# A change to a kernel

A Trainium2 kernel in raw Bass. Each change is traced through the code before it is run; then its result is given, and at the end why.

## The inputs

From the reference program:

~~~python
D_MODEL = 1024
BATCH = 1
SEQ = 256
DEPTH = 1
SC_WIDTH = D_MODEL // 4
SC_GROUPS = 4
SC_KERNEL = 3
SB_HEAD_DIM = 64
SB_HEADS = (D_MODEL // 4) // SB_HEAD_DIM
SB_WIDTH = SB_HEADS * SB_HEAD_DIM
SB_BLOCK = 128
SSM_INNER = D_MODEL // 2
SSM_HEAD_DIM = 64
SSM_HEADS = SSM_INNER // SSM_HEAD_DIM
SSM_GROUPS = 2
SSM_STATE = 64
SSM_CONV = 4
SSM_CHUNK = 256
SSM_CONV_DIM = SSM_INNER + 2 * SSM_GROUPS * SSM_STATE
N_BRANCH = 3
FFN_HIDDEN = -(-8 * D_MODEL // (3 * 256)) * 256
NORM_EPS = 1e-6
N_MOD = 6
PROJ_SIZES = (SC_WIDTH, SC_WIDTH, SC_WIDTH,
              SB_WIDTH, SB_WIDTH, SB_WIDTH,
              SSM_INNER, SSM_CONV_DIM, SSM_HEADS,
              D_MODEL, D_MODEL, D_MODEL)
IN_PROJ = sum(PROJ_SIZES)
MIX_WIDTH = D_MODEL
ATTN_WIDTH = MIX_WIDTH // 2
POOL_WIDTH = MIX_WIDTH - ATTN_WIDTH
N_HEADS = 8
HEAD_DIM = ATTN_WIDTH // N_HEADS
DILATED_BRANCHES = ((128, 1), (512, 4), (2048, 16))
MAX_SPAN = 2048
Q_BLOCK = 128
POOL_WINDOWS = (2, 4, 8, 16)
def setup_inputs(seed=0):
    out = dict(first_inputs(seed))
    for name, value in second_inputs(seed + 1).items():
        if name != "x":
            out[name + "_2"] = value
    return out
def setup_inputs(seed=0):
    import zlib
    import numpy as np
    out = dict(_drawn_inputs(seed))
    spreads = {}
    factors = {'ssm_conv_b': 8.0,
     'ssm_d': 6.394,
     'ssm_norm_w': 4.662,
     'b_ada_2': 5.412,
     'norm1_g_2': 5.341,
     'pool_scale_2': 3.599,
     'norm2_g_2': 3.697}
    for name, (base, spread) in spreads.items():
        noise = np.random.default_rng([zlib.crc32(name.encode()), seed]).standard_normal(out[name].shape)
        drawn = base * np.exp(spread * noise) if base else spread * noise
        out[name] = __import__('jax').numpy.asarray(drawn.astype(out[name].dtype))
    for name, factor in factors.items():
        out[name] = (out[name] * factor).astype(out[name].dtype)
    return out
~~~

## The kernel

This version passes the check below. Parts that the changes do not touch are left out, as marked.

~~~python
from contextlib import ExitStack
import numpy as np
import concourse.bass as bass
from concourse import mybir
ALU = mybir.AluOpType
ACT = mybir.ActivationFunctionType
F32 = mybir.dt.float32
F32R = mybir.dt.float32r
U32 = mybir.dt.uint32
X = mybir.AxisListType.X
P = 128
D = 1024
T = 256
NT = T // P
KC = D // P
UNIT = 2048
RING = 3
# ... lines 18 to 20 left out
TOPK = 16
# ... lines 22 to 30 left out
ORDER = [("xbc", j) for j in range(3)] + [("sc", j) for j in range(3)] + [("qk", 0), ("qk", 1), ("v", 0)]
# ... lines 32 to 39 left out
AT = {name: n for n, name in enumerate(ORDER)}
UNITS = len(ORDER)
# ... lines 42 to 51 stand in the diff
    if n < LATE_AT:
        return n - EARLY_ROWS
# ... lines 54 to 62 left out
    last = EXPERTS_EACH - FEW
# ... lines 64 to 76 left out
SMALL_N = _at
def build(nc, stream, mod_w, small, x, band, final_g, experts, out):
# ... lines 79 to 85 stand in the diff
        def rounded(name, host, at, *dims):
            t = nc.alloc_sbuf_tensor_at(name, [P, int(np.prod(dims))], F32R, offset=start[host] + 4 * at)
            return cut(t, 0, *dims)
        def cut(t, at, *dims):
            n = int(np.prod(dims))
            v = t[:, at:at + n]
            if len(dims) == 2:
                return v.rearrange("p (a b) -> p a b", a=dims[0])
            if len(dims) == 3:
                return v.rearrange("p (a b c) -> p a b c", a=dims[0], b=dims[1])
            return v
        ring = sb("ring", RING * UNIT)
        mod_ring = sb("mod_ring", 2 * UNIT)
        gate_area = sb("gate_area", 24 * T)
# ... lines 100 to 104 left out
        xn = sb("xn", NT * D)[:, :].rearrange("p (t d) -> p t d", t=NT)
        hT_flat = sb("hT", KC * T)
        hT = hT_flat[:, :].rearrange("p (k t) -> p k t", k=KC)
        mT_flat = sb("mT", KC * T)
        mT = mT_flat[:, :].rearrange("p (k t) -> p k t", k=KC)
        diag = sb("diag", D)
        gate_row = sb("gate_row", D)
        spare = sb("spare", UNIT)
# ... lines 113 to 115 left out
        cols = sb("cols", 64)
        stat = sb("stat", 64)
        dtb = sb("dtb", 192)
        ps = ctx.enter_context(nc.psum_tensor("ps", [P, 8, 512], F32))
        BM, BX = 2, 7
        B3 = 3
# ... lines 122 to 124 left out
        slot = [cut(ring, s * UNIT, UNIT) for s in range(RING)]
        gates = cut(gate_area, 0, 24, T)
# ... lines 127 to 147 left out
        sc = cut(areaA, 3090, 6, T)
        cx = cut(areaA, 4626, 2, T + 2)
        ya = cut(areaA, 5142, 2, T)
        qk = cut(areaA, 5654, 4, T)
        v1 = cut(areaA, 6678, NT, T)
        zg = cut(areaA, 7190, 4, T)
        sbl = cut(areaB, 0, 4, 384)
        sba = cut(areaB, 1536, 4, 384)
# ... lines 156 to 163 left out
        hid = cut(areaA, 512, 2, T)
        hid_h, hid_l = rounded("hid_h", "areaA", 1024, 2, T), rounded("hid_l", "areaA", 512, 2, T)
# ... lines 166 to 171 stand in the diff
        band_sb = cut(areaA, 4096, NT, 4, T)
        pooled = cut(areaA, 6144, 4, T)
# ... lines 174 to 200 left out
        w_in = [sem(f"w_in{s}") for s in range(RING)]
        unit_done = sem("unit_done")
# ... lines 203 to 207 left out
        evac = sem("evac")
        diag_ready, row_mm, row_ready = sem("diag_ready"), sem("row_mm"), sem("row_ready")
        dt_mm, dt_lin, dt_exp, dt_one, dt_log, a_exp, a_ready = (
            sem("dt_mm"), sem("dt_lin"), sem("dt_exp"), sem("dt_one"), sem("dt_log"), sem("a_exp"), sem("a_ready"))
        conv_done, xbc_ready = sem("conv_done"), sem("xbc_ready")
        sb_z, sb_log, sb_lk, sb_sum, sb_arg, sb_att, sb_out, sb_y = (
            sem("sb_z"), sem("sb_log"), sem("sb_lk"), sem("sb_sum"), sem("sb_arg"), sem("sb_att"), sem("sb_out"),
# ... lines 215 to 221 left out
        res_done = sem("res_done")
        silu_done, hid_ready, hid_step = sem("silu_done"), sem("hid_ready"), sem("hid_step")
# ... lines 224 to 229 stand in the diff
        at_read = sem("at_read")
        pool_mm, pool_ev, pool_out, pool_y = sem("pool_mm"), sem("pool_ev"), sem("pool_out"), sem("pool_y")
# ... lines 232 to 241 left out
        mod_early_in = [sem(f"mod_early_in{n}") for n in range(MOD_EARLY)]
        mod_summed, mod_used, mod_read = sem("mod_summed"), sem("mod_used"), sem("mod_read")
# ... lines 244 to 246 left out
        class Steps:
# ... lines 248 to 252 left out
            def wait(self, back=0):
                self.eng.wait_ge(self.s, self.n - back)
        block = ctx.enter_context(nc.Block())
        @block.sync
        def _(sp):
            n_c, n_late = SMALL["c2"][1], SMALL["pool_w"][0]
            sp.dma_start(sm[:, 0:n_c], small[:, 0:n_c]).then_inc(c_in, 16)
            def load_pair(j):
                for m in (2 * j, 2 * j + 1):
                    sp.dma_start(mod_place(m), mod_w[m]).then_inc(mod_arrived(m)[0], 16)
            def first_load(s):
                sp.dma_start(slot[s], stream[s]).then_inc(w_in[s], 16)
            load_pair(0)
            sp.dma_start(x_sb, x).then_inc(x_in, 16)
            sp.dma_start(sm[:, n_c:n_late], small[:, n_c:n_late]).then_inc(small_in, 16)
            load_pair(1)
            load_pair(2)
            first_load(0)
# ... lines 271 to 277 stand in the diff
                    sp.wait_ge(lo_pool, RING * i + (s - RING + 1 - SPLIT0))
                else:
                    sp.wait_ge(unit_done, RING * i + (s - RING + 1))
# ... lines 281 to 287 stand in the diff
                load(edge, s, RING * edge + s >= SPLIT0 + RING)
            with sp.Fori(edge + 1, edge2) as i:
                for s in range(RING):
# ... lines 291 to 295 left out
            sp.wait_ge(out_ready, 1)
            sp.dma_start(out[0:P, :], xn[:, 0, :]).then_inc(out_done, 16)
            for b in range(2):
                sp.wait_ge(out_ready, 2 + b)
                sp.dma_start(out[P:2 * P, 512 * b:512 * b + 512], xn[:, 1, 512 * b:512 * b + 512]).then_inc(out_done, 16)
            sp.wait_ge(out_done, 48)
        @block.tensor
        def _(pe):
# ... lines 304 to 310 stand in the diff
                    if m < MOD_EARLY and not columns:
                        at = 8 * (m % 2) + 2 * (m // 2) + b
                        o = ps[:, early_bank(m // 2), at:at + 1]
                    else:
                        o = columns[b] if columns else ps[:, BM, 2 * m + b:2 * m + b + 1]
                    at = T * sum_place(m) + b * P
# ... lines 317 to 319 left out
            def mod_units(*ms):
                for m in ms:
                    pe.wait_ge(mod_summed, m + 1)
                    if m in MOD_READS:
                        pe.wait_ge(mod_read, MOD_EARLY // 2 + MOD_READS.index(m))
                    elif m in (4, 6):
                        pe.wait_ge(mod_read, (1, 3)[m // 2 - 2])
                    mod_sum_over_partitions(m)
            def gemm_T(w, bank, rhs, new=None):
                for b in range(2):
                    for k in range(KC):
                        if new is not None and b == 0:
                            hT_chunk(new, k)
                        at = (b * KC + k) * P
                        last = mm(ps[:, bank, b * T:(b + 1) * T], w[:, at:at + P], rhs[:, k, :],
                                  start=(k == 0), stop=(k == KC - 1))
                return last
# ... lines 337 to 341 left out
            def mm3(o, lhs, rhs, start, stop, **kw):
                mm(o, lhs[1], rhs[0], start=start, stop=False, **kw)
                mm(o, lhs[0], rhs[1], start=False, stop=False, **kw)
                return mm(o, lhs[0], rhs[0], start=False, stop=stop, **kw)
            hT_parts = (hT_h, hT_l)
            def gemm3_T(w, bank, new=None):
                for b in range(2):
                    for k in range(KC):
                        if new is not None and b == 0:
                            hT_chunk(new, k)
                        at = (b * KC + k) * P
# ... lines 353 to 356 left out
            def bank_free():
                n = evacs[0]
                evacs[0] += 1
# ... lines 360 to 368 stand in the diff
                    for k in range(KC):
                        last = nc.tensor.transpose(ps[:, B3 + k // 2, (k % 2) * T + t * P:(k % 2) * T + (t + 1) * P],
                                                   xn[:, t, k * P:(k + 1) * P], c_("ident"))
# ... lines 372 to 392 left out
            def wide(kind, j, lhs, late_first=False):
                w = arrived(kind, j)
                bank = B3 + 2 * (j // 2)
                for t in range(NT):
                    for k in range(4):
                        kk = 4 * (j % 2) + k
                        last = mm(ps[:, bank + t, :], lhs[:, kk, t * P:(t + 1) * P], w[:, 512 * k:512 * k + 512],
                                  start=(kk == (4 if late_first else 0)), stop=(kk == (3 if late_first else KC - 1)),
                                  skip_group_check=late_first)
                last.then_inc(unit_done, 1)
# ... lines 403 to 406 left out
            def xbc_part(j, *ks):
                w = arrived("xbc", j)
                for b in range(2):
                    for k in ks:
                        pe.wait_ge(hT_act, k + 1)
                        at = (b * KC + k) * P
                        last = mm(ps[:, (0, 1, BX)[j], b * T:(b + 1) * T], w[:, at:at + P], hT[:, k, :],
                                  start=(k == 0 and b == 0), stop=(k == KC - 1), skip_group_check=True)
                if KC - 1 in ks:
                    last.then_inc(unit_done, 1)
# ... lines 417 to 423 left out
            mod_units(6, 7)
            xbc_part(2, 2, 3, 4, 5)
# ... lines 426 to 448 stand in the diff
                q, k = qk[r, h // 2, :], qk[r, 2 + h // 2, :]
                if part == 0:
# ... lines 451 to 456 stand in the diff
            last.then_inc(sb_z, 1)
            for j in range(2):
                proj_T("z", j)
            for j in range(12):
                proj_T("gl", j)
                if j == 3:
                    mod_units(*range(8, 12))
                if j == 2:
                    pe.wait_ge(sb_lk, 1)
                    for h in range(4):
                        sb_scores(h, 0, False)
                        mm(ps[:, B3 + h, P:T], c_("ones"), sbl[:, h, T:T + P], start=False, stop=False)
                        mm(ps[:, B3 + h, 0:T], c_("suffix"), sbl[:, h, 0:T], start=False, stop=True)
# ... lines 470 to 481 left out
                if j == 5:
                    pe.wait_ge(a_ready, 1)
                    pe.wait_ge(x_tok_ready, NT)
                    acs = ps[:, BX, 0:16]
# ... lines 486 to 491 stand in the diff
                    pe.wait_ge(evac, 9)
                    for h in range(4):
                        r = slice(64 * (h % 2), 64 * (h % 2) + 64)
                        o = ps[r, BX, (h // 2) * T:(h // 2) * T + T]
                        mm(o, v1[:, 0, 64 * h:64 * h + 64], sba[:, h, 0:T], start=True, stop=True)
                        last = mm(o[:, P:T], v1[:, 1, 64 * h:64 * h + 64], sba[:, h, T:T + P], start=False, stop=True,
                                  skip_group_check=True)
# ... lines 499 to 501 left out
                    for h in range(8):
                        o = ps[:, B3 + h // 2, (h % 2) * T:(h % 2) * T + T]
                        mm(o, a_rep[:, h, :], sm[:, lo:lo + T], start=True, stop=True)
# ... lines 505 to 511 stand in the diff
                        r = slice(64 * g, 64 * g + 64)
                        mm(ps[:, B3 + g, 0:T], xbc[r, 4, 0:P], xbc[r, 5, :], start=True, stop=True)
                        last = mm(ps[:, B3 + g, T:T + P], xbc[r, 4, P:T], xbc[r, 5, P:T], start=True, stop=True)
                    last.then_inc(bc_mm, 1)
                if j == 8:
                    pe.wait_ge(w_ready, 16)
                    for h in range(8):
# ... lines 519 to 522 left out
                        last = mm(o[:, P:T], x_tok[:, 1, 64 * h:64 * h + 64], decay[:, h, T:T + P], start=False, stop=True,
                                  skip_group_check=True)
# ... lines 525 to 536 left out
            for j in range(4):
                if j == 1:
                    pe.wait_ge(yms, 1)
                    pe.wait_ge(evac, 23)
# ... lines 541 to 544 left out
                at = 0
# ... lines 546 to 561 left out
            def down(w, first, final):
                for f in range(2):
                    for t in range(NT):
                        for n in range(2):
                            cols_f = slice(f * D + 512 * n, f * D + 512 * n + 512)
                            last = mm3(ps[:, B3 + 2 * n + t, :],
                                       [v[:, f, t * P:(t + 1) * P] for v in (hid_h, hid_l)],
                                       [v[:, cols_f] for v in w], first and f == 0, final and f == 1,
                                       skip_group_check=True)
# ... lines 571 to 771 left out
        def _(act):
# ... lines 773 to 786 left out
            def hT_part(n):
                for k in range(KC) if n == 0 else (0, 1, 4, 5):
                    act.wait_ge(x_T, KC // 2 * n + k // 2 + 1)
                    src = ps[:, B3 + k // 2, (k % 2) * T:(k % 2) * T + T]
# ... lines 791 to 796 stand in the diff
                act.wait_ge(col_ready, 15)
                for k in range(KC):
# ... lines 799 to 810 stand in the diff
            def half_copy(n, h, half):
                act.wait_ge(row_mm, 2 * n + h + 1)
                A(half, ps[:, BX, :], ACT.Identity).then_inc(row_ready, 1)
# ... lines 814 to 818 left out
            A(cols[:, 48:64], c_("c", 0, 16), ACT.Silu).then_inc(c_silu, 1)
            act.wait_ge(x_in, 16)
            squares(0, [x_sb[:, t, :] for t in range(NT)], [xn[:, t, :] for t in range(NT)])
            square_root(0, 2)
# ... lines 823 to 844 stand in the diff
            step.wait()
# ... lines 846 to 866 stand in the diff
                if j == 6:
# ... lines 868 to 878 left out
            act.wait_ge(unit_done, DONE("wo", 3))
# ... lines 880 to 886 left out
            for f in range(2):
                act.wait_ge(unit_done, DONE("gu", f))
                A(sg[:, f, :], ps[:, f, 0:T], ACT.Silu).then_inc(silu_done, 1)
                split_hi(SPLIT0 + 3 + f)
            with act.Fori(1, PAIRS) as i:
                for f in range(2):
                    act.wait_ge(unit_done, 3 * i + (AT["gu", 2 + f] - 3 + 1))
                    act.wait_ge(hid_ready, 2 * i + (f - 1))
                    A(sg[:, f, :], ps[:, f, 0:T], ACT.Silu).then_inc(silu_done, 1)
# ... lines 896 to 900 left out
            act.wait_ge(unit_done, DONE("dn", PAIRS - 1))
# ... lines 902 to 918 left out
            def att_exp(b):
                act.wait_ge(at_max, b + 1)
                for n in range(4):
                    for t, (lo, hi) in enumerate(((0, P), (P, 384))):
                        A(pnrm[:, n, lo:hi], pexp[:, n, lo:hi], ACT.Exp, scale=0.125,
                          bias=stat[:, 4 * t + n:4 * t + n + 1]).then_inc(at_exp, 1)
# ... lines 925 to 943 left out
            for g in range(4):
                A(mT[:, 4 + g, :], flat_ps[:, g * T:(g + 1) * T], ACT.Identity,
                  scale=c_("pool_scale", g, g + 1)).then_inc(act_step if g < 3 else pool_y, 1)
# ... lines 947 to 982 left out
            def gate_exp(n):
                act.wait_ge(top_v, n + 1)
                v = gate_h[0][:, n, :] if n < 2 else gate_h[(n - 1) % 2]
                A(v, v, ACT.Exp).then_inc(top_exp, 1)
# ... lines 987 to 996 left out
            for g in range(HEADS * GROUPS):
# ... lines 998 to 1004 left out
                if g == HEADS * GROUPS - 2:
                    act.wait_ge(res_done, NT * 3 + 1)
                    A(xn[:, 0, :], x_sb[:, 0, :], ACT.Square, accum_out=stat[:, 16:17]).then_inc(sq_sum, 1)
# ... lines 1008 to 1016 left out
        def _(pool):
            def load_mods(m0, m1):
                with pool.Fori(m0 // 2, m1 // 2) as i:
                    for n in range(2):
                        pool.wait_ge(mod_summed, 2 * i + (n - 1))
                        pool.sem_inc(pool_go, 1)
# ... lines 1023 to 1029 stand in the diff
                pool.dma_start(cut(mod_ring, (m % 2) * UNIT, UNIT),
                               mod_w[bass.ds(i * 2 + m, 1)].rearrange("o p n -> p (o n)")).then_inc(mod_in[m % 2], 16)
            def split_lo(u, i=0):
                s = u % RING
                pool.wait_ge(hi_ready, i * RING + (u - SPLIT0 + 1))
                nc.gpsimd.tensor_tensor(w_lo[s][:, HALF:], slot[s][:, HALF:], w_hi[s][:, HALF:].bitcast(F32),
                                        ALU.subtract).then_inc(lo_pool, 1)
            def hT_split(n):
                for m, k in enumerate((0, 1, 4, 5)):
# ... lines 1039 to 1044 stand in the diff
            split_lo(SPLIT0 + 2)
            split_lo(SPLIT0 + 3)
# ... lines 1047 to 1060 left out
            for n in range(EXPERTS_EACH):
# ... lines 1062 to 1066 left out
                if n == LATE_AT:
                    pool.wait_ge(unit_done, DONE("wq", HEADS - 1))
# ... lines 1069 to 1074 left out
        def _(dve):
# ... lines 1076 to 1096 left out
            def hT_part(n):
                dve.wait_ge(col_ready, (8, 10, 11, 15)[n])
                for k in (2, 3, 6, 7):
                    dve.wait_ge(x_T, KC // 2 * n + k // 2 + 1)
                    src = ps[:, B3 + k // 2, (k % 2) * T:(k % 2) * T + T]
                    scale, bias = (cols[:, c + k:c + k + 1] for c in (16 * n, 16 * n + 8))
# ... lines 1103 to 1129 left out
            def mod_units(m0, m1, between=None):
                for m in range(m0, m1, 2):
                    if m == 0:
                        dve.wait_ge(c_silu, 1)
                    elif m >= 4:
                        dve.wait_ge(mod_used, m - 2 if m < MOD_EARLY else max(MOD_EARLY, m - 6))
                    for n in range(2):
                        dve.wait_ge(*mod_arrived(m + n))
                    vec = cols[:, 48 + 8 * (m // 24):56 + 8 * (m // 24)]
                    for at, ins in enumerate(mod_products([mod_place(m), mod_place(m + 1)], sum_place(m), vec,
                                                          step.wait)):
                        step(ins)
                        if at == 7 and between:
                            between()
            def early_columns(j):
                dve.wait_ge(small_in, 16)
                dve.wait_ge(mod_used, 2 * j + 2)
                here, bias, summed = (v.rearrange("p (g c) -> p g c", g=2)[:, :, 2 * j:2 * j + 2]
                                      for v in (modT[:, 0:16], c_("mod_b", 0, 16), ps[:, early_bank(j), 0:16]))
                V.tensor_tensor(here, summed, bias, ALU.add).then_inc(mod_read, 1)
# ... lines 1150 to 1153 left out
                V.tensor_copy(cols[:, 8 + 2 * j:10 + 2 * j], modT[:, 2 * j:2 * j + 2]).then_inc(col_ready, 1)
            def modulation(m0, m1):
# ... lines 1156 to 1158 left out
                dve.wait_ge(mod_read, MOD_EARLY // 2 + MOD_READS.index(m1))
# ... lines 1160 to 1166 left out
            def residual(n, r, rows):
                dve.wait_ge(row_ready, rows)
                for t in range(NT):
# ... lines 1170 to 1177 left out
                    step.wait()
                    V.tensor_tensor(x_sb[:, t, :], x_sb[:, t, :], xn[:, t, :], ALU.add).then_inc(res_done, 1)
            step(V.memset(xbc_raw[:, :, 0:3], 0.0))
            step(V.memset(cx[:, :, 0:2], 0.0))
            mod_units(0, 2)
            normalise(0, rstd(0, 1))
# ... lines 1184 to 1191 stand in the diff
                            dve.wait_ge(evac, b // 2 + 1)
                        step(V.tensor_scalar(xbc[:, b, :], xbc_raw[:, b, 0:T], w, None, ALU.mult))
                    else:
                        step.wait(5)
                        ins = V.scalar_tensor_tensor(out=xbc[:, b, :], in0=xbc_raw[:, b, k:k + T], scalar=w,
                                                     in1=xbc[:, b, :], op0=ALU.mult, op1=ALU.add)
                        if k < 3:
# ... lines 1199 to 1217 stand in the diff
            step(V.scalar_tensor_tensor(out=dtb[:, 128:144], in0=u, scalar=-1.0, in1=e, op0=ALU.add,
                                        op1=ALU.subtract))
            step(V.reciprocal(dtb[:, 144:160], u))
            step.wait()
# ... lines 1222 to 1224 left out
            dve.wait_ge(dt_lin, 2)
            step(V.tensor_tensor(lin, lin, l, ALU.add))
            step.wait()
            step(V.tensor_tensor(dt, lin, dtb[:, 160:176], ALU.add))
            step.wait()
            dve.wait_ge(a_exp, 1)
            V.scalar_tensor_tensor(out=a.rearrange("p (t h) -> p t h", t=NT),
                                   in0=dt.rearrange("p (t h) -> p t h", t=NT), scalar=-1.0,
# ... lines 1233 to 1238 stand in the diff
            step.wait()
            for k in range(3):
                for b in range(2):
# ... lines 1242 to 1244 left out
                    else:
                        step.wait(1)
                        step(V.scalar_tensor_tensor(out=ya[:, b, :], in0=cx[:, b, k:k + T], scalar=w,
# ... lines 1248 to 1254 stand in the diff
                step(V.scalar_tensor_tensor(out=sbl[:, h, :], in0=ps[:, B3 + h, 0:384], scalar=0.0,
                                            in1=sbl[:, h, :], op0=ALU.max, op1=ALU.add))
            step.wait()
# ... lines 1258 to 1270 stand in the diff
            for h in range(8):
                col = ps[:, B3 + h // 2, (h % 2) * T:(h % 2) * T + T]
                V.scalar_tensor_tensor(out=decay[:, h, 0:T], in0=col, scalar=dtb[:, 176 + h:177 + h],
                                       in1=c_("ssm_bias", 0, T), op0=ALU.subtract, op1=ALU.add).then_inc(dec_arg, 1)
# ... lines 1275 to 1280 stand in the diff
                    dve.wait_ge(dec_exp, h // 4 + 1)
                for t, (lo, hi) in enumerate(((0, T), (T, 384))):
# ... lines 1283 to 1289 stand in the diff
                                            in1=ps[:, B3 + 2 + b // 2, (b % 2) * T:(b % 2) * T + T],
                                            op0=ALU.mult, op1=ALU.add))
            step.wait()
# ... lines 1293 to 1301 stand in the diff
            for b in range(4):
# ... lines 1303 to 1306 left out
            step.wait()
# ... lines 1308 to 1310 left out
            step.wait()
            spread(0, modT[:, 16:24])
# ... lines 1313 to 1319 stand in the diff
                    dve.wait_ge(evac, 23)
                banks = (3, 4, 5) if j % 2 == 0 else (6, 7, 0)
                pr = prod[3 * (j % 2):3 * (j % 2) + 3]
                for n in range(3):
                    step(V.tensor_tensor(pr[n], ps[:, banks[n], :].rearrange("p (b t) -> p b t", b=2),
                                         gates[:, 8 * n + 2 * j:8 * n + 2 * j + 2, :], ALU.mult))
                step.wait()
# ... lines 1327 to 1333 stand in the diff
            dve.wait_ge(res_done, 2)
            normalise(1, rstd(2, 1))
# ... lines 1336 to 1349 left out
            with dve.Fori(1, PAIRS) as i:
                split_lo(SPLIT0 + 5 - 3, i)
                dve.wait_ge(unit_done, 3 * i + (AT["dn", 0] - 3 + 1))
# ... lines 1353 to 1368 left out
            step.wait()
# ... lines 1370 to 1662 left out
    w_in = f["w_in"]
    at = np.cumsum([0, 768, 256, 256, 256, 512, 768, 8, 3072])
# ... lines 1665 to 1680 left out
    stream = np.stack([kinds[kind][j] for kind, j in ORDER])
# ... lines 1682 to 1715 left out
~~~

## The check

Each version is built for the chip and then run in the instruction-level simulator with its race detector on. The run must end, and the outputs must be finite and agree with the reference within bounds. A version can fail by a data race, a semaphore race, a deadlock, NaN or inf, wrong values, a read of memory that it has not written, or a refusal by the build. The simulator fills memory that was never written with NaN and refuses most reads of bytes that still belong to an earlier tile.

## Change 1, to the kernel above

~~~diff
--- before.py
+++ after.py
@@ -42,10 +42,15 @@
 SPLIT0 = AT["gu", 0]
 SPLITS = AT["wo2", 1] - SPLIT0
 HALF = 3 * UNIT // 4
+FIRST, EARLY_END = AT["sc", 0], AT["br", 0]
+MIDDLE = UNIT // 2
 MODS = 48
 MOD_EARLY = 8
 MOD_FRONT = 28
 MOD_READS = [8, 20, 48]
+POOL_LOADS = {7: 10, 9: 12, 10: 14, 13: 16, 14: 18, 16: 20, 18: 22, 22: 24}
+def ring_count(u):
+    return 16 * (u // RING + 1) if u < RING else 16 * (u // RING)
 def DONE(kind, j):
     return AT[kind, j] + 1
 def row_before(n):
@@ -79,7 +84,7 @@
     with ExitStack() as ctx:
         start = {}
         def sb(name, n, dt=F32):
-            start[name] = nc.sbuf_base
+            start[name] = -(-nc.sbuf_base // 32) * 32
             return ctx.enter_context(nc.sbuf_tensor(name, [P, n], dt))
         def sem(name):
             return ctx.enter_context(nc.semaphore(name))
@@ -166,6 +171,15 @@
         w_hi = [rounded(f"w_hi{s}", "gate_area", s * UNIT, UNIT) for s in range(RING)]
         w_lo = [rounded(f"w_lo{s}", "areaB", s * UNIT, UNIT) for s in range(RING)]
         hT_h, hT_l = rounded("hT_h", "mT", 0, KC, T), rounded("hT_l", "hT", 0, KC, T)
+        early_hi = [rounded("hi_spare", "spare", 0, UNIT), rounded("hi_xn", "xn", 0, UNIT),
+                    rounded("hi_diag", "diag", 0, UNIT)]
+        ring_lo = [rounded(f"ring_lo{s}", "ring", s * UNIT, UNIT) for s in range(RING)]
+        def early_slot(u):
+            return cut(gate_area, (u - FIRST) * UNIT, UNIT) if u < FIRST + RING else slot[u % RING]
+        def early_low(u):
+            return w_hi[u - FIRST] if u < FIRST + RING else ring_lo[u % RING]
+        def early_high(u):
+            return early_hi[u % RING]
         qk2 = cut(areaA, 0, 8, T)
         v2 = cut(areaA, 2048, NT, 512)
         u2 = cut(areaA, 3072, NT, 512)
@@ -224,6 +238,9 @@
         hi_ready = sem("hi_ready")
         lo_dve, lo_pool = sem("lo_dve"), sem("lo_pool")
         hTh_act, hT_lo = sem("hTh_act"), sem("hT_lo")
+        w_in_gate = [sem(f"w_in_gate{s}") for s in range(RING)]
+        early_hi_ready, early_lo_dve, early_lo_pool = sem("early_hi_ready"), sem("early_lo_dve"), sem("early_lo_pool")
+        hTh_first, hTl_dve, hTl_pool = sem("hTh_first"), sem("hTl_dve"), sem("hTl_pool")
         at_s, at_max, at_exp, at_p, at_T, at_pT, at_pv, at_o = (
             sem("at_s"), sem("at_max"), sem("at_exp"), sem("at_p"), sem("at_T"), sem("at_pT"), sem("at_pv"),
             sem("at_o"))
@@ -271,7 +288,13 @@
             first_load(1)
             load_pair(3)
             first_load(2)
+            for s in range(RING):
+                sp.wait_ge(mod_summed, 3 + s)
+                sp.dma_start(early_slot(FIRST + s), stream[FIRST + s]).then_inc(w_in_gate[s], 16)
             sp.dma_start(sm[:, n_late:], small[:, n_late:]).then_inc(late_in, 16)
+            for s in range(RING):
+                sp.wait_ge(unit_done, s + 1)
+                sp.dma_start(slot[s], stream[FIRST + RING + s]).then_inc(w_in[s], 16)
             def load(i, s, split):
                 if split:
                     sp.wait_ge(lo_dve, RING * i + (s - RING + 1 - SPLIT0))
@@ -281,7 +304,7 @@
                 sp.dma_start(slot[s], stream[bass.ds(RING * i + s, 1)].rearrange("o p n -> p (o n)"))\
                     .then_inc(w_in[s], 16)
             edge, edge2 = (SPLIT0 + RING) // RING, (SPLIT0 + SPLITS + RING) // RING
-            with sp.Fori(1, edge) as i:
+            with sp.Fori(3, edge) as i:
                 for s in range(RING):
                     load(i, s, False)
             for s in range(RING):
@@ -304,7 +327,7 @@
             mm = nc.tensor.matmul
             def arrived(kind, j):
                 u = AT[kind, j]
-                pe.wait_ge(w_in[u % RING], 16 * (u // RING + 1))
+                pe.wait_ge(w_in[u % RING], ring_count(u))
                 return slot[u % RING]
             def mod_sum_over_partitions(m, columns=None):
                 for b in range(2):
@@ -360,9 +383,40 @@
                 if n >= 2:
                     pe.wait_ge(evac, n - 1)
                 return n % 2
+            def early_half(u, b):
+                if b == 0:
+                    pe.wait_ge(early_lo_dve, u - FIRST + 1)
+                else:
+                    pe.wait_ge(early_lo_pool, u - FIRST + 1)
             def proj_T(kind, j):
-                w = arrived(kind, j)
-                gemm_T(w, bank_free(), hT).then_inc(unit_done, 1)
+                u, bank = AT[kind, j], bank_free()
+                w = early_high(u), early_low(u)
+                for b in range(2):
+                    early_half(u, b)
+                    for k in range(KC):
+                        at = (b * KC + k) * P
+                        last = mm3(ps[:, bank, b * T:(b + 1) * T], [v[:, at:at + P] for v in w],
+                                   [v[:, k, :] for v in hT_parts], k == 0, k == KC - 1)
+                last.then_inc(unit_done, 1)
+            def proj_first():
+                bank = bank_free()
+                w = early_high(FIRST), early_low(FIRST)
+                pe.wait_ge(hTh_first, KC)
+                for b in range(2):
+                    early_half(FIRST, b)
+                    for k in range(KC):
+                        at = (b * KC + k) * P
+                        for n in range(2):
+                            mm(ps[:, bank, b * T:(b + 1) * T], w[n][:, at:at + P], hT_h[:, k, :],
+                               start=(b == 0 and k == 0 and n == 0), stop=False, skip_group_check=True)
+                pe.wait_ge(hTl_dve, 4)
+                pe.wait_ge(hTl_pool, 4)
+                for b in range(2):
+                    for k in range(KC):
+                        at = (b * KC + k) * P
+                        last = mm(ps[:, bank, b * T:(b + 1) * T], w[0][:, at:at + P], hT_l[:, k, :],
+                                  start=False, stop=(k == KC - 1), skip_group_check=True)
+                last.then_inc(unit_done, 1)
             def transposes(n):
                 for t in range(NT):
                     pe.wait_ge(xn_ready, NT * n + t + 1)
@@ -426,23 +480,25 @@
             for j in range(3):
                 xbc_part(j, 6, 7)
             evacs[0] = 3
-            proj_T("sc", 0)
-            pe.wait_ge(evac, 3)
+            pe.wait_ge(hTh_first, 2)
             for t in range(NT):
                 for k in range(KC):
-                    last = mm(ps[:, BX, 8 * t:8 * t + 8], hT[:, k, t * P:(t + 1) * P],
+                    last = mm(ps[:, B3, 8 * t:8 * t + 8], hT[:, k, t * P:(t + 1) * P],
                               c_("w_dt", 8 * k, 8 * k + 8), start=(k == 0), stop=(k == KC - 1))
             last.then_inc(dt_mm, 1)
+            proj_first()
             for j in range(1, 3):
                 proj_T("sc", j)
             for j in range(2):
                 proj_T("qk", j)
-            w = arrived("v", 0)
             bank = bank_free()
+            w = early_high(AT["v", 0]), early_low(AT["v", 0])
             for t in range(NT):
                 for k in range(KC):
-                    last = mm(ps[:, bank, t * T:(t + 1) * T], hT[:, k, t * P:(t + 1) * P], w[:, k * T:(k + 1) * T],
-                              start=(k == 0), stop=(k == KC - 1))
+                    if t == 0 and k % 4 == 0:
+                        early_half(AT["v", 0], k // 4)
+                    last = mm3(ps[:, bank, t * T:(t + 1) * T], [v[:, k, t * P:(t + 1) * P] for v in hT_parts],
+                               [v[:, k * T:(k + 1) * T] for v in w], k == 0, k == KC - 1)
             last.then_inc(unit_done, 1)
             def sb_scores(h, part, stop):
                 r = slice(64 * (h % 2), 64 * (h % 2) + 64)
@@ -451,6 +507,7 @@
                     return mm(ps[:, B3 + h, 0:T], k[:, 0:P], q[:, :], start=True, stop=stop)
                 return mm(ps[:, B3 + h, T:T + P], k[:, P:T], q[:, P:T], start=True, stop=stop)
             pe.wait_ge(evac, 8)
+            pe.wait_ge(dt_lin, 1)
             for h in range(4):
                 sb_scores(h, 0, True)
                 last = sb_scores(h, 1, True)
@@ -486,6 +543,7 @@
                     mm(acs[:, 0:8], c_("tri"), dtb[:, 16:24], start=True, stop=True)
                     mm(acs[:, 8:16], c_("ones"), dtb[:, 16:24], start=True, stop=False)
                     mm(acs[:, 8:16], c_("tri"), dtb[:, 24:32], start=False, stop=True).then_inc(acs_col_mm, 1)
+                    mod_units(*range(12, 16))
                 if j == 6:
                     pe.wait_ge(acs_read, 1)
                     pe.wait_ge(sb_att, 1)
@@ -505,7 +563,6 @@
                         last = mm(o[:, P:T], a_rep[:, 8 + h, :], c_("tri"), start=False, stop=True,
                                   skip_group_check=True)
                     last.then_inc(acs_mm, 1)
-                    mod_units(*range(12, 16))
                 if j == 7:
                     pe.wait_ge(dec_arg, 16)
                     for g in range(2):
@@ -791,6 +848,10 @@
                     act.wait_ge(col_ready, 2 * (k // 2) + 2 if n == 0 else (8, 10, 11, 15)[n])
                     scale, bias = (cols[:, c + k:c + k + 1] for c in (16 * n, 16 * n + 8))
                     A(hT[:, k, :], src, ACT.Identity, scale=scale, bias=bias).then_inc(hT_act, 1)
+                    if n == 0 and k % 2:
+                        for m in (k - 1, k):
+                            A(hT_h[:, m, :], ps[:, B3 + k // 2, (m % 2) * T:(m % 2) * T + T], ACT.Identity,
+                              scale=cols[:, m:m + 1], bias=cols[:, 8 + m:9 + m]).then_inc(hTh_first, 1)
                     if n in (1, 2):
                         A(hT_h[:, k, :], src, ACT.Identity, scale=scale, bias=bias).then_inc(hTh_act, 1)
             def hT_tile(t):
@@ -799,12 +860,20 @@
                     act.wait_ge(x_T, KC // 2 * (3 + t) + 2 * (k // 4) + 2)
                     A(hT[:, k, t * P:(t + 1) * P], ps[:, B3 + t + 2 * (k // 4), (k % 4) * P:(k % 4 + 1) * P],
                       ACT.Identity, scale=cols[:, 48 + k:49 + k], bias=cols[:, 56 + k:57 + k]).then_inc(hT_act, 1)
+            def early_split(u):
+                if u < FIRST + RING:
+                    act.wait_ge(w_in_gate[u - FIRST], 16)
+                else:
+                    act.wait_ge(w_in[u % RING], ring_count(u))
+                    act.wait_ge(unit_done, u - RING + 1)
+                for half in (slice(0, MIDDLE), slice(MIDDLE, UNIT)):
+                    A(early_high(u)[:, half], early_slot(u)[:, half], ACT.Identity).then_inc(early_hi_ready, 1)
             def copy_out(kind, j, dst, func=ACT.Identity, scale=1.0, bank=0, w=512):
                 act.wait_ge(unit_done, DONE(kind, j))
                 src = ps[:, bank, :].rearrange("p (b t) -> p b t", b=2)
                 A(dst, src, func, scale=scale).then_inc(evac, 1)
             def split_hi(u, i=0):
-                act.wait_ge(w_in[u % RING], i * 16 + 16 * (u // RING + 1))
+                act.wait_ge(w_in[u % RING], i * 16 + ring_count(u))
                 if u >= SPLIT0 + RING:
                     act.wait_ge(unit_done, i * RING + (u - RING + 1))
                 A(w_hi[u % RING], slot[u % RING], ACT.Identity).then_inc(hi_ready, 1)
@@ -823,22 +892,37 @@
             act.wait_ge(small_in, 16)
             A(dtb[:, 32:40], c_("a_log"), ACT.Exp).then_inc(a_exp, 1)
             hT_part(0)
-            n = 0
-            for j in range(3):
+            def xbc_out(j):
                 copy_out("xbc", j, xbc_raw[:, 2 * j:2 * j + 2, 3:], bank=(0, 1, BX)[j])
-                n += 1
-            for j in range(3):
-                copy_out("sc", j, sc[:, 2 * j:2 * j + 2, :], bank=n % 2)
-                n += 1
+            def sc_out(j):
+                copy_out("sc", j, sc[:, 2 * j:2 * j + 2, :], bank=(AT["sc", j]) % 2)
+            def qk_out(j):
+                copy_out("qk", j, qk[:, 2 * j:2 * j + 2, :], scale=(0.125 if j == 0 else 1.0), bank=AT["qk", j] % 2)
+            def z_out(j):
+                copy_out("z", j, zg[:, 2 * j:2 * j + 2, :], func=ACT.Silu, bank=AT["z", j] % 2)
+            def gl_out(j):
+                copy_out("gl", j, gates[:, 2 * j:2 * j + 2, :], func=ACT.Sigmoid, bank=AT["gl", j] % 2)
+            early_split(3)
+            xbc_out(0)
+            early_split(4)
+            xbc_out(1)
+            xbc_out(2)
+            early_split(5)
+            sc_out(0)
+            early_split(6)
             act.wait_ge(dt_lin, 2)
             A(dtb[:, 64:80], dtb[:, 48:64], ACT.Exp, scale=-1.0).then_inc(dt_exp, 1)
+            sc_out(1)
+            early_split(7)
+            sc_out(2)
+            early_split(8)
             act.wait_ge(dt_one, 1)
             A(dtb[:, 96:112], dtb[:, 80:96], ACT.Ln).then_inc(dt_log, 1)
-            for j in range(2):
-                copy_out("qk", j, qk[:, 2 * j:2 * j + 2, :], scale=(0.125 if j == 0 else 1.0), bank=n % 2)
-                n += 1
-            copy_out("v", 0, v1, bank=n % 2)
-            n += 1
+            qk_out(0)
+            early_split(9)
+            qk_out(1)
+            early_split(10)
+            copy_out("v", 0, v1, bank=AT["v", 0] % 2)
             z4 = ps[:, B3:B3 + 4, 0:384]
             act.wait_ge(sb_z, 1)
             step(A(sbl, z4, ACT.Abs))
@@ -846,21 +930,24 @@
             step(A(sbl, sbl, ACT.Exp, scale=-1.0))
             step.wait()
             A(sbl, sbl, ACT.Ln, bias=1.0).then_inc(sb_log, 1)
+            early_split(11)
+            z_out(0)
             for b in range(6):
                 act.wait_ge(conv_done, b + 1)
                 A(xbc[:, b, :], xbc[:, b, :], ACT.Silu, bias=c_("ssm_b", b, b + 1)).then_inc(xbc_ready, 1)
-            for j in range(2):
-                copy_out("z", j, zg[:, 2 * j:2 * j + 2, :], func=ACT.Silu, bank=n % 2)
-                n += 1
+            z_out(1)
+            early_split(12)
             for j in range(12):
-                copy_out("gl", j, gates[:, 2 * j:2 * j + 2, :], func=ACT.Sigmoid, bank=n % 2)
-                n += 1
+                gl_out(j)
+                if AT["gl", j] + 2 < EARLY_END:
+                    early_split(AT["gl", j] + 2)
                 if j == 4:
-                    act.wait_ge(sb_arg, 1)
-                    A(sba, sba, ACT.Exp).then_inc(sb_att, 1)
                     for t in range(NT):
                         act.wait_ge(xs_T, t + 1)
                         A(x_tok[:, t, :], ps[:, BX, :], ACT.Identity).then_inc(x_tok_ready, 1)
+                if j == 3:
+                    act.wait_ge(sb_arg, 1)
+                    A(sba, sba, ACT.Exp).then_inc(sb_att, 1)
                 if j == 6:
                     act.wait_ge(sb_out, 1)
                     A(yb, ps[:, BX, :].rearrange("p (b t) -> p b t", b=2), ACT.Identity).then_inc(sb_y, 1)
@@ -1023,7 +1110,6 @@
                         pool.dma_start(cut(mod_ring, n * UNIT, UNIT),
                                        mod_w[bass.ds(2 * i + n, 1)].rearrange("o p n -> p (o n)"))\
                             .then_inc(mod_in[n], 16)
-            load_mods(MOD_EARLY, MOD_FRONT + 2)
             def load_mod(m, i=0):
                 pool.wait_ge(mod_summed, i * 2 + (m - 1))
                 pool.sem_inc(pool_go, 1)
@@ -1039,6 +1125,26 @@
                     pool.wait_ge(hTh_act, 4 * (n - 1) + m + 1)
                     nc.gpsimd.tensor_tensor(hT_l[:, k, :], hT[:, k, :], hT_h[:, k, :].bitcast(F32),
                                             ALU.subtract).then_inc(hT_lo, 1)
+            def early_lo(u):
+                pool.wait_ge(early_hi_ready, 2 * (u - FIRST) + 2)
+                nc.gpsimd.tensor_tensor(early_low(u)[:, MIDDLE:], early_slot(u)[:, MIDDLE:],
+                                        early_high(u)[:, MIDDLE:].bitcast(F32), ALU.subtract).then_inc(early_lo_pool, 1)
+            load_mod(8)
+            load_mod(9)
+            early_lo(3)
+            early_lo(4)
+            pool.wait_ge(dt_mm, 1)
+            pool.wait_ge(hTh_first, KC)
+            for k in (0, 1, 4, 5):
+                nc.gpsimd.tensor_tensor(hT_l[:, k, :], hT[:, k, :], hT_h[:, k, :].bitcast(F32), ALU.subtract)\
+                    .then_inc(hTl_pool, 1)
+            for u in range(5, EARLY_END):
+                early_lo(u)
+                if u in POOL_LOADS:
+                    load_mod(POOL_LOADS[u])
+                    load_mod(POOL_LOADS[u] + 1)
+            for m in range(26, MOD_FRONT + 2):
+                load_mod(m)
             split_lo(SPLIT0)
             split_lo(SPLIT0 + 1)
             hT_split(1)
@@ -1184,8 +1290,12 @@
             for m in range(1, MOD_EARLY // 2):
                 mod_units(2 * m, 2 * m + 2, lambda: early_columns(m - 1))
             early_columns(MOD_EARLY // 2 - 1)
-            for k in range(4):
-                for b in range(6):
+            def early_lo(unit):
+                dve.wait_ge(early_hi_ready, 2 * (unit - FIRST) + 1)
+                V.tensor_tensor(early_low(unit)[:, 0:MIDDLE], early_slot(unit)[:, 0:MIDDLE],
+                                early_high(unit)[:, 0:MIDDLE].bitcast(F32), ALU.subtract).then_inc(early_lo_dve, 1)
+            def conv_taps(k, blocks):
+                for b in blocks:
                     w = c_("ssm_w", 4 * b + k, 4 * b + k + 1)
                     if k == 0:
                         if b % 2 == 0:
@@ -1199,19 +1309,30 @@
                             step(ins)
                         else:
                             ins.then_inc(conv_done, 1)
-                if k == 2:
-                    step.wait()
             dt, a, ea = dtb[:, 0:16], dtb[:, 16:32], dtb[:, 32:40]
             mag, e, u, l, lin = dtb[:, 48:64], dtb[:, 64:80], dtb[:, 80:96], dtb[:, 96:112], dtb[:, 112:128]
+            conv_taps(0, (0, 1))
+            early_lo(3)
+            conv_taps(0, (2, 3, 4, 5))
+            early_lo(4)
             dve.wait_ge(dt_mm, 1)
+            dve.wait_ge(hTh_first, KC)
+            for k in (2, 3, 6, 7):
+                V.tensor_tensor(hT_l[:, k, :], hT[:, k, :], hT_h[:, k, :].bitcast(F32), ALU.subtract).then_inc(hTl_dve, 1)
             step(V.tensor_tensor(lin.rearrange("p (t h) -> p t h", t=NT),
-                                 ps[:, BX, 0:16].rearrange("p (t h) -> p t h", t=NT),
+                                 ps[:, B3, 0:16].rearrange("p (t h) -> p t h", t=NT),
                                  c_("dt_b").unsqueeze(1).to_broadcast([P, NT, 8]), ALU.add))
             step.wait()
             V.scalar_tensor_tensor(out=mag, in0=lin, scalar=-1.0, in1=lin, op0=ALU.mult, op1=ALU.max)\
                 .then_inc(dt_lin, 1)
             V.tensor_scalar(lin, lin, 0.0, None, ALU.max).then_inc(dt_lin, 1)
-            mod_units(8, 10)
+            conv_taps(1, range(6))
+            early_lo(5)
+            conv_taps(2, range(6))
+            step.wait()
+            conv_taps(3, range(6))
+            early_lo(6)
+            mod_units(8, 10, lambda: early_lo(7))
             dve.wait_ge(dt_exp, 1)
             V.tensor_scalar(u, e, 1.0, None, ALU.add).then_inc(dt_one, 1)
             dve.wait_ge(dt_one, 1)
@@ -1233,6 +1354,7 @@
                                    in1=ea.unsqueeze(1).to_broadcast([P, NT, 8]), op0=ALU.mult, op1=ALU.mult)\
                 .then_inc(a_ready, 1)
             dve.wait_ge(a_ready, 1)
+            early_lo(8)
             V.tensor_copy(a_rep, a.unsqueeze(2).to_broadcast([P, 16, P])).then_inc(a_ready, 1)
             dve.wait_ge(evac, 6)
             step(V.tensor_tensor(cx[:, :, 2:], sc[:, 2:4, :], sc[:, 4:6, :], ALU.mult))
@@ -1248,7 +1370,9 @@
                                                     in1=ya[:, b, :], op0=ALU.mult, op1=ALU.add))
             step.wait()
             V.tensor_tensor(ya, ya, sc[:, 0:2, :], ALU.mult).then_inc(ya_ready, 1)
-            mod_units(10, 12)
+            mod_units(10, 12, lambda: early_lo(9))
+            early_lo(10)
+            mod_units(12, 14)
             z4 = ps[:, B3:B3 + 4, 0:384]
             dve.wait_ge(sb_log, 1)
             for h in range(4):
@@ -1258,13 +1382,20 @@
             dve.wait_ge(late_in, 16)
             V.tensor_tensor(sbl, sbl, c_("sb_keep").unsqueeze(1).to_broadcast([P, 4, 384]), ALU.mult)\
                 .then_inc(sb_lk, 1)
-            mod_units(12, 16)
+            early_lo(11)
+            early_lo(12)
+            mod_units(14, 16, lambda: early_lo(13))
+            mod_units(16, 18, lambda: early_lo(14))
             dve.wait_ge(sb_sum, 1)
             V.tensor_tensor(sba, z4, c_("sb_bias").unsqueeze(1).to_broadcast([P, 4, 384]), ALU.add)\
                 .then_inc(sb_arg, 1)
-            mod_units(16, 20)
+            early_lo(15)
+            mod_units(18, 20)
+            early_lo(16)
+            early_lo(17)
             dve.wait_ge(acs_col_mm, 1)
             V.tensor_copy(dtb[:, 176:192], ps[:, BX, 0:16]).then_inc(acs_read, 1)
+            early_lo(18)
             mod_units(20, 22)
             dve.wait_ge(acs_mm, 1)
             dve.wait_ge(acs_read, 1)
@@ -1275,6 +1406,7 @@
                 V.scalar_tensor_tensor(out=decay[:, h, T:384], in0=col[:, P:T], scalar=dtb[:, 184 + h:185 + h],
                                        in1=c_("ssm_bias", T, 384), op0=ALU.subtract, op1=ALU.add)\
                     .then_inc(dec_arg, 1)
+            early_lo(19)
             dve.wait_ge(bc_mm, 1)
             for h in range(8):
                 if h % 4 == 0:
@@ -1283,7 +1415,7 @@
                     V.scalar_tensor_tensor(out=decay[:, h, lo:hi], in0=decay[:, h, lo:hi],
                                            scalar=dt[:, 8 * t + h:8 * t + h + 1], in1=ps[:, B3 + h // 4, lo:hi],
                                            op0=ALU.mult, op1=ALU.mult).then_inc(w_ready, 1)
-            mod_units(22, 24)
+            early_lo(20)
             dve.wait_ge(y_mm, 1)
             for b in range(4):
                 step(V.scalar_tensor_tensor(out=yc[:, b, :], in0=xbc[:, b, :], scalar=c_("ssm_d", b, b + 1),
@@ -1293,9 +1425,11 @@
             step(V.tensor_tensor(yc, yc, zg, ALU.mult))
             step.wait()
             V.tensor_tensor(ysq, yc, yc, ALU.mult).then_inc(ysq_ready, 1)
+            early_lo(21)
             dve.wait_ge(ysum_mm, 1)
             V.tensor_scalar(ysq[:, 0:2, :], ps[:, BX, :].rearrange("p (b t) -> p b t", b=2), 1.0 / (2 * P), EPS, ALU.mult,
                             ALU.add).then_inc(yms, 1)
+            early_lo(22)
             dve.wait_ge(yroot, 1)
             step(V.reciprocal(ysq[:, 0:2, :], ysq[:, 0:2, :]))
             step.wait()
@@ -1313,7 +1447,7 @@
             step(V.scalar_tensor_tensor(out=cols[:, 16:24], in0=modT[:, 32:40], scalar=1.0, in1=c_("g_pre_ffn"),
                                         op0=ALU.add, op1=ALU.mult))
             V.tensor_copy(cols[:, 24:32], modT[:, 24:32]).then_inc(col_ready, 2)
-            mod_units(24, 26)
+            mod_units(22, 24)
             for j in range(4):
                 dve.wait_ge(unit_done, DONE("br", j))
                 if j == 0:
@@ -1327,7 +1461,7 @@
                 step(V.tensor_tensor(pr[0], pr[0], pr[1], ALU.add))
                 step.wait()
                 V.tensor_tensor(mT[:, 2 * j:2 * j + 2, :], pr[0], pr[2], ALU.add).then_inc(merged, 1)
-            mod_units(26, MOD_FRONT)
+            mod_units(24, MOD_FRONT)
             split_lo(SPLIT0)
             split_lo(SPLIT0 + 1)
             residual(0, rstd(1, 2), 2)
~~~

### Trace

1. Hunks in order.
- Constants: FIRST, EARLY_END, MIDDLE, POOL_LOADS and `ring_count`.
- `start` rounded up to 32 bytes.
- Views: `early_hi` (over spare, xn, diag plus gate_row), `ring_lo`, `early_slot`, `early_low`.
- New semaphores: `w_in_gate`, `early_*`, `hTh_first`, `hTl_*`.
- SP: units FIRST.. go into gate_area, the next three into the ring, and Fori starts at 3.
- PE: `arrived` uses `ring_count`; `proj_T` becomes a three-product split; `proj_first` is new; the dt matmul moves from BX to B3; v is split; `sb_z` also waits for dt_lin; `mod_units(12..15)` moves from j==6 to j==5.
- ACT: `hT_h` copies, `early_split`, reordered copies; `sb_att` moves to j==3.
- Pool: single `load_mod` calls between `early_lo` calls.
- DVE: `early_lo` calls, taps in pieces, regrouped `mod_units`.

2. Unit numbers. ORDER begins xbc 0-2, sc 3-5, qk 6-7, v 8. The waits on evac 23 and the two z and twelve gl projections give z 9-10, gl 11-22, br 23. So FIRST = 3, EARLY_END = 23 and gl j is unit 11+j.

3. Are the ring counts right? Slot 0 receives unit 0 (16), unit 6 (32), then unit 9 from Fori i=3 (48). `ring_count(6)` = 32 and `ring_count(9)` = 48. The Fori load of unit 9 waits for unit_done 9-2 = 7, so unit 6 is finished. Units 3-5 use `w_in_gate`. Consistent.

4. Views and halves. gate_area is 24*256 = 6144 words, exactly three units. `early_low(3)` is `w_hi[0]` on the same bytes, so the subtraction is in place, elementwise. gates are written by `gl_out` only from unit 11 on, after units 3-5 are done. `early_split(4)` writes over xn after `hT_part(0)` has waited for x_T 4. Each half is 1024 words; b=0 reads columns 0-1023, matching `early_half(u, 0)`. Reuse of a high buffer waits for unit_done u-2, that is unit u-3 finished. These orders hold.

5. In-place hT_l. Pool and DVE overwrite hT after `dt_mm` 1 and `hTh_first` 8. The dt matmuls follow every xbc matmul on PE, and the Trainium skill (TensorE: Matmul & The Clock Gate) states that matmuls start and end in program order, so no fp32 read of hT remains. `proj_first` waits for 4 and 4. Closed.

6. Bank B3 for dt. It held the transposes of k=0,1. PE waits for `hTh_first` 2, after both copies of that bank. The DVE read finishes before `dt_lin`, and `sb_z` waits for it. BX no longer needs evac 3 at that place. Closed.

7. Do the queues advance through the first units? DVE performs `early_lo(3)`, `early_lo(4)`, `dt_lin`, then 5, 6 and 7. ACT's split 6 follows `sc_out(0)` and split 7 follows `sc_out(1)`, which needs unit 4 and so only lows of 4. `early_lo(7)` sits inside `mod_units(8, 10, ...)`, whose wait is mod_used max(8, 2) = 8, met by PE's `mod_units(6, 7)`. Pool loads 8 and 9 at mod_summed 7 and 8. No cycle here.

8. Middle trips. `mod_units(10, 12)` waits for mod_used 8, and `mod_units(12, 14)` for max(8, 6) = 8. `mod_units(14, 16)` waits for max(8, 8) = 8. Pool loads 10-11 after u=7, 12-13 after u=9 and 14-15 after u=10, each held only by a mod_summed count already produced. `early_lo(11)`, `early_lo(12)` and `early_lo(13)` need ACT splits after `copy_out("v")`, `z_out(1)` and `gl_out(0)`, hence PE units 8, 10 and 11, whose lows are earlier in DVE's order. They pass.

9. Next on DVE: `mod_units(16, 18, lambda: early_lo(14))`. The code is `elif m >= 4: dve.wait_ge(mod_used, m - 2 if m < MOD_EARLY else max(MOD_EARLY, m - 6))`, so m=16 waits for mod_used 10. `between()` runs only after `at == 7`, past that wait. Can mod_used reach 10? The increment is in left-out lines, but its unit is fixed by `early_columns`, which waits for 2*j+2 before reading both columns of vectors 2j and 2j+1: one per m. Likewise m-6 for the pair m, m+1 matches eight places. After PE's m=0..7 the value is 8.

10. Where does PE consume m=8 and m=9? In the gl loop: `proj_T("gl", j)` and then `if j == 3: mod_units(*range(8, 12))`. Thus `proj_T("gl", 3)` comes first. That is unit 14, and `early_half(14, 0)` executes `pe.wait_ge(early_lo_dve, 14 - 3 + 1)` = 12.

11. Count of early_lo_dve before the wait at m=16: units 3 through 13, eleven increments. The twelfth is `early_lo(14)`, behind the wait for mod_used 10. So DVE waits for PE's sums of m=8 and 9, and PE waits for DVE's low half of unit 14. Could another queue break this? early_lo_dve is raised only by DVE's `early_lo`, and mod_used comes from PE's sums; the printed call at j==3 is the one that includes 8 and 9. ACT split 14 follows `gl_out(1)` and does not help. The old `proj_T` waited for no DVE product, so PE could reach j==3 while DVE stood at `mod_units(16, 20)`.

12. Does the moved `mod_units(12..15)` matter? It is at j==5, later than the stop. DVE's `mod_units(20, 22)` needs mod_used 14, but neither engine gets there. The diag reuse by `spread(0, ...)` is later as well and rests on left-out lines around ysum_mm.

13. Weighing: memory orders traced through unit 13 close, and nothing before gl 3 shows a wrong value. The cycle between `wait_ge(mod_used, 10)` on DVE and `wait_ge(early_lo_dve, 12)` on PE is in fixed in-order queues, so it occurs on every schedule. The forecast is a run that stops with PE at gl unit 14 and DVE at vector 16; the residual doubt is the unprinted increment of mod_used.

Verdict before the run: it deadlocks (chance of passing: 5 in 100).

### Result

The version deadlocked.

~~~text
DeadlockException: Deadlock detected!
simulate(): machine quiescent with 41 timeline(s) still parked — deadlock:
  core 0 I-3802: parked on SemWait { wait: SyncWait { sync_type: semaphore, id: 109, ant_name: Some("unit_done"), wait_mode: sem_ge_imm, wait_value: Some(15), wait_reg: None }, receive_overhead_ns: 8 }
  core 0 I-4499: parked on SemWait { wait: SyncWait { sync_type: semaphore, id: 232, ant_name: Some("mod_summed"), wait_mode: sem_ge_imm, wait_value: Some(17), wait_reg: None }, receive_overhead_ns: 8 }
  core 0 I-6086: parked on SemWait { wait: SyncWait { sync_type: semaphore, id: 233, ant_name: Some("mod_used"), wait_mode: sem_ge_imm, wait_value: Some(10), wait_reg: None }, receive_overhead_ns: 11 }
  core 0 I-8827: parked on SemWait { wait: SyncWait { sync_type: semaphore, id: 109, ant_name: Some("unit_done"), wait_mode: sem_ge_reg, wait_value: None, wait_reg: Some("SP_tmp_100") }, receive_overhead_ns: 0 }
[cut]
~~~

## Trying a fix

Steps 9 to 11 found it: `mod_used` 10 in the message is DVE's wait at m=16, and `unit_done` 15 is unit 14 unfinished; the message is cut before any `early_lo_dve` line. The low half of unit 14 must precede that wait, as its inputs need no later sum.

~~~diff
--- before.py
+++ after.py
@@ -1386,5 +1386,6 @@
             early_lo(12)
             mod_units(14, 16, lambda: early_lo(13))
-            mod_units(16, 18, lambda: early_lo(14))
+            early_lo(14)
+            mod_units(16, 18)
             dve.wait_ge(sb_sum, 1)
             V.tensor_tensor(sba, z4, c_("sb_bias").unsqueeze(1).to_broadcast([P, 4, 384]), ALU.add)\
~~~

ACT splits unit 14 after `gl_out(1)`, which needs only lows through 12, so `early_lo(14)` completes and PE reaches the sums of m=8 to 11. The later printed waits, 12 at m=18 and 14 at m=20, are met at j==3 and j==5. The risk is a second hidden cycle, likely around `mod_units(22, 24)`, which now follows the whole gl part while the later PE sums are left out, or a late reuse of xn, spare or diag. Chance of passing: 72 in 100.

The patched version passed the check.

The run confirms that computing the low half of unit 14 before the wait at vector 16 cures the cycle, and that the feared second cycle and late buffer reuse do not show in the simulator; the patched version was not run on a chip. It gives up running `early_lo(14)` amid the products of vectors 16 and 17. Moving PE's `mod_units(*range(8, 12))` ahead of `proj_T("gl", 3)` would break this cycle as well, by the printed waits.

## Why change 1 failed

The rule comes from the code: two in-order queues stop when each waits for a signal that the other raises only after its own wait. In the earlier passing kernel `proj_T` waited for no DVE split, so PE always reached its sums. A chip would hang too (not run); the Trainium skill's page Debugging Trainium Hangs lists unsatisfiable semaphore waits as a cause.

The trace in hindsight. The forecast of a deadlock was right, and steps 9 to 11 decided it; their numbers agree with the code and with the message. Step 9 rested on the unprinted increment of `mod_used`, taken as one per vector from `early_columns`; the message settles that 10 is awaited and not reached, though it prints no value reached, so the step of one per vector stays inferred. Step 12 left the reuse of diag open on left-out lines, and the passing of the patched version gives no sign of a fault there in the simulator. No second fault showed.

To carry over. When a projection is made to wait for a product of another engine's queue, list every signal that the projecting queue raises only after that projection and check that the producer queue does not wait for one of them, directly or through a third queue, before it makes the product, including waits at the head of a helper that runs the product as a callback.
